# A layer with state-space mixing, dilated-window attention and product-key expert lookup

A Trainium2 kernel in raw Bass, and a series of changes to it. Each change is traced through the code, then its result is given.

The kernel runs one layer for 256 prompt tokens and 64 sample tokens, held feature-major in slices of one SBUF `arena`. SP streams weight tiles through a four-slot `ring`. The PE projects them into PSUM banks, ScalarE evacuates the banks, and DVE and Pool do the state-space scan over eight quads. Attention then loops over `NJ` = 4 heads of three dilation groups: scores go to banks 3 to 6, probabilities are transposed on the PE, cached keys and values arrive in two slots each, and the result gathers in bank 0. Merging, normalisation and expert lookup with indirect DMA follow. All order between engines comes from semaphores compared with constants or with counts computed from the loop indices; the PE raises some of these semaphores once at its start.

## The inputs

The reference program's inputs, by name, type and shape:

~~~text
x_prompt: float32 [1, 256, 2048]
x_sample: float32 [8, 8, 2048]
cache_kv_w128: float32 [8, 128, 2, 4, 128]
cache_kv_w512: float32 [8, 512, 2, 4, 128]
cache_kv_w2048: float32 [8, 2048, 2, 4, 128]
state_ssm: float32 [8, 64, 64, 2]
w_in: float32 [2048, 9728]
ssm_log_dt: float32 [64]
ssm_a_re: float32 [64, 64]
ssm_a_im: float32 [64, 64]
ssm_b_re: float32 [64, 64, 16]
ssm_b_im: float32 [64, 64, 16]
ssm_c_re: float32 [64, 16, 64]
ssm_c_im: float32 [64, 16, 64]
ssm_d: float32 [1024]
ssm_w_glu: float32 [1024, 1024]
w_branch_ssm: float32 [1024, 2048]
w_branch_attn: float32 [512, 2048]
w_out: float32 [2048, 2048]
ln1_g: float32 [2048]
ln1_b: float32 [2048]
peer_w_q: float32 [2048, 2048]
peer_sub_keys_1: float32 [128, 128]
peer_sub_keys_2: float32 [128, 128]
peer_u: float32 [16384, 2048]
peer_v: float32 [16384, 2048]
ln2_g: float32 [2048]
ln2_b: float32 [2048]
~~~

## The kernel

This version passes the check below. Parts that the changes do not touch are left out, as marked.

~~~python
from contextlib import ExitStack, contextmanager
import numpy as np
import concourse.bass as bass
from concourse import mybir
F32 = mybir.dt.float32
I32 = mybir.dt.int32
U32 = mybir.dt.uint32
ALU = mybir.AluOpType
ACT = mybir.ActivationFunctionType
AX = mybir.AxisListType
P = 128
D = 2048
KT = D // P
SEQ = 256
NB, NS = 8, 8
SAMPLE = NB * NS
T = SEQ + SAMPLE
PT = SEQ // P
TOK_TILES = [(0, P), (1, P), (2, SAMPLE)]
WS = 1024
QUADS = WS // P
STILES = 64 * 64 // P
PER_QUAD = STILES // QUADS
NFIN = 1 + NB
HD = 128
NG, NJ = 3, 4
WINDOWS, DILS = (128, 512, 2048), (1, 4, 16)
NHEAD = NG * NJ
QKV_TILES = 3 * NHEAD
CLASSES = (1, 4, NS)
CBLK = sum(CLASSES)
CSLOTS = 2
FAR = 1.0e30
PH, PK, PTOP = 8, 128, 16
EXPERTS = PH * PTOP
TILE_HEADS = (PH, PH, PH // 2)
CHUNK = 4
URING, VRING = 4, 8
ALPHA = 2.0 ** 0.25
EPS = 1e-5
NEG = -3.0e38
ROUND = 1.5 * 2.0 ** 23
TWO_PI_HI = 6.28125
TWO_PI_LO = 2.0 * float(np.pi) - TWO_PI_HI
PI_SAFE = 3.1415925
RING = 4
WSLOT = KT * P
PER_HEAD = 3 * NG
N_PRE = 8
N_SSM = N_PRE + 3 * QUADS
BODY = 4
FILL = 4
O_FILL = N_PRE + 2 * QUADS
N_X = QUADS + QKV_TILES
N_GLU = N_X + QUADS // 2
N_MERGE = N_GLU + 3 * KT
N_OUT = N_MERGE + KT
N_ALL = N_OUT + KT
assert N_SSM + (NJ - 1) * FILL == N_X
class Chain:
    def __init__(self, eng, sem):
        self.eng, self.sem, self.done, self.base, self.i, self.per = eng, sem, 0, 0, None, 0
    def link(self, ins):
        self.done += 1
        ins.then_inc(self.sem, 1)
        if self.i is None:
            self.eng.wait_ge(self.sem, self.done)
        else:
            self.eng.wait_ge(self.sem, self.i * self.per + self.done)
    @contextmanager
    def loop(self, steps, per):
        base = self.done
        with self.eng.Fori(0, steps) as i:
            self.i, self.per = i, per
            yield i
        assert self.done - base == per, (self.done - base, per)
        self.i, self.done = None, base + steps * per
class Region:
    def __init__(self, arena, lo, hi):
        self.arena, self.at, self.hi = arena, lo, hi
    def take(self, *shape):
        n = int(np.prod(shape))
        lo = self.at
        self.at += n + n % 2
        assert self.at <= self.hi, (self.at, self.hi, shape)
        v = self.arena[:, lo:lo + n]
        if len(shape) > 1:
            c = "abcd"[:len(shape)]
            v = v.rearrange(f"p ({' '.join(c)}) -> p {' '.join(c)}", **dict(zip(c[1:], shape[1:])))
        return v
def spread(ap, dim, n):
    shape = list(ap.shape)
    return ap.unsqueeze(dim).to_broadcast(shape[:dim] + [n] + shape[dim:])
def layer_kernel(nc, A, O):
    with ExitStack() as ctx:
        COLS = 53200
        arena = ctx.enter_context(nc.sbuf_tensor("arena", [P, COLS], F32))
        ps = ctx.enter_context(nc.psum_tensor("ps", [P, 8, 512], F32))
        def sem(name):
            return ctx.enter_context(nc.semaphore(name))
        r = Region(arena, 0, COLS)
        xT = r.take(KT, T)
        ring = r.take(RING, WSLOT)
        ident = r.take(P)
        lo_qkv = r.at
        qkv = r.take(QKV_TILES, T)
# ... lines 107 to 126 left out
        ypre = r.take(T)
        braw = r.take(2, P)
        craw = r.take(2, P)
        bbq = r.take(2, P)
# ... lines 131 to 142 left out
        r = Region(arena, lo_a, hi_rot)
        kc = r.take(CSLOTS, CBLK, P)
        vc = r.take(CSLOTS, CBLK, P)
        lo_qz = r.at
        qz0 = r.take(NB * 72)
        qz1 = r.take(NB * 264)
        qz2 = r.take(SAMPLE * 65)
        hi_qz = r.at
        qs = r.take(NG, T)
        vs = r.take(NG, T)
        pt1 = r.take(NG * PT, P)
        ptc = r.take(NG, SAMPLE)
        r = Region(arena, hi_rot, COLS)
        so = r.take(QUADS, T)
# ... lines 157 to 160 left out
        nsl = r.take(NG)
        vtok = r.take(PT, NG, P)
        vnew = r.take(NG, P)
        s0 = r.take(NG, P)
        sc = r.take(NG, P)
        sn = r.take(NG, SAMPLE)
        scn = arena[:, r.at - NG * (P + SAMPLE):r.at]
        st = r.take(3, 4)
        sig = r.take(2, T)
        s1 = r.take(NG, SEQ)
        pt0 = r.take(NG, P)
        ptn = r.take(NG, SAMPLE)
        assert r.at <= lo_fin
        r = Region(arena, lo_a, hi_rot)
        mT = r.take(KT, T)
        gsg = r.take(2, 2, T)
        gp = r.take(2, 2, T)
        sq = r.take(KT, T)
        var, rv, rs, nt = (r.take(T) for _ in range(4))
        ln1 = r.take(2, KT)
        onesm = r.take(P)
        r = Region(arena, lo_qkv, lo_a)
        htok = r.take(3, D)
        v16 = r.take(2, PTOP)
        i16 = r.take(2, PTOP)
# ... lines 186 to 229 left out
        idx_ready = sem("expert_indices")
        b_in, c_in = sem("b_in"), sem("c_in")
        bb_ready, bt_done, bt_ready = sem("b_scaled"), sem("b_transposed"), sem("b_staged")
        cc_ready = sem("c_staged")
        bu_ready, bu_free = sem("bu_ready"), sem("bu_free")
# ... lines 235 to 239 left out
        att_in = sem("attention_constants")
        kcs = [sem(f"k_cache_{k}") for k in range(CSLOTS)]
        vcs = [sem(f"v_cache_{k}") for k in range(CSLOTS)]
        k_used, v_used = sem("k_cache_used"), sem("v_cache_used")
        qz_zero, qs_ready, vs_ready, qz_ready = sem("qz_zero"), sem("qs"), sem("vs"), sem("qz")
        nsl_ready = sem("slopes_staged")
        vt_done, vt_ready = sem("v_transposed"), sem("v_token_major")
        sc0_done, sc1_done, scs_done = sem("scores_0"), sem("scores_1"), sem("scores_sample")
        mx, ex = sem("softmax_max"), sem("softmax_exp")
        p_ready = sem("probabilities")
        pt_done, pt_ready = sem("p_transposed"), sem("p_staged")
        o_done, o_ready = sem("attended"), sem("attention_out")
        sg_ready, merged = sem("gates_sigmoid"), sem("merged")
        ln_in = sem("ln1_in")
        resid, mean_done, cent, sq_ready, var_done = (
            sem("residual"), sem("mean"), sem("centred"), sem("squared"), sem("variance"))
        rv_ready, rs_ready, nrm, h_done = sem("rv"), sem("rsqrt"), sem("normed"), sem("h_feature")
        qh_ready, psc_done, sx_ready = sem("query_staged"), sem("subkey_scores"), sem("scores_out")
        packed = sem("sample_heads_packed")
        ht_done, ht_ready = sem("h_transposed"), sem("h_token_major")
        peer_in = sem("peer_small_in")
        gd_ready, ge_ready, topk_done = sem("gate_diff"), sem("gate_exp"), sem("topk")
        usem = [sem(f"u_rows_{k}") for k in range(URING)]
        vsem = [sem(f"v_rows_{k}") for k in range(VRING)]
        u_used, v_used2 = sem("u_rows_used"), sem("v_rows_used")
# ... lines 265 to 267 left out
        passed = sem("waits_passed")
        def hold(eng):
            eng.sem_inc(passed, 1)
        def slot(k):
            return ring[:, k, :].rearrange("p (k m) -> p k m", m=P)
        block = ctx.enter_context(nc.Block())
        @block.sync
        def _(sp):
            def load(k, src, cols=WSLOT):
                sp.dma_start(ring[:, k, 0:cols], src).then_inc(wsem[k], 16)
            def w(n, k=None):
                load(n % RING, A["w"][n])
# ... lines 280 to 283 left out
            for dst, name in ((s_dt, "log_dt"), (s_are, "a_re"), (s_aim, "a_im"),
                              (s_h0, "h0"), (mask, "mask"), (dskip, "dskip"), (ident, "ident")):
                sp.dma_start(dst, A[name]).then_inc(small_in, 16)
            for n in range(1, RING):
                w(n)
            sp.dma_start(braw, A["ssm_b"][0]).then_inc(b_in, 16)
            sp.dma_start(craw, A["ssm_c"][0]).then_inc(c_in, 16)
            for n in range(RING, N_PRE):
                sp.wait_ge(used, n - RING + 1)
                w(n)
            with sp.Fori(0, QUADS // BODY) as i:
                for k in range(3 * BODY):
                    q = i * BODY + k // 3
                    sp.wait_ge(used, i * (3 * BODY) + (N_PRE - RING + k + 1))
                    load(k % RING, A["w"][i * (3 * BODY) + (N_PRE + k)])
                    if k % 3 == 2:
                        sp.wait_ge(bb_ready, q + 1)
                        sp.dma_start(braw, A["ssm_b"][q + 1]).then_inc(b_in, 16)
                        sp.wait_ge(cc_ready, q + 1)
                        sp.dma_start(craw, A["ssm_c"][q + 1]).then_inc(c_in, 16)
            for n in range(N_SSM, N_SSM + RING - 1):
                sp.wait_ge(used, n - RING + 1)
                w(n)
            sp.wait_ge(fin_done, STILES + 2)
            sp.dma_start(O["ssm"], fin).then_inc(stored, 16)
            sp.wait_ge(g_ready, QUADS + 1)
            for dst, name in ((dist, "dist"), (slopes, "slopes")):
                sp.dma_start(dst, A[name]).then_inc(att_in, 16)
            sp.dma_start(dist_c[0:SAMPLE], A["dist_c"]).then_inc(att_in, 16)
            sp.dma_start(dist_n[0:SAMPLE], A["dist_n"]).then_inc(att_in, 16)
            def caches(j, bs, name, buf, sems, used_):
                for b in bs:
                    sp.wait_ge(used_, j * NB + (b + 1))
                    sp.dma_start(buf[:, b % CSLOTS], A[name][j * NB + b]).then_inc(sems[b % CSLOTS], 16)
            def keys(j, *bs):
                caches(j, bs, "k_cache", kc, kcs, k_used)
            def values(j, *bs):
                caches(j, bs, "v_cache", vc, vcs, v_used)
            def fill(j, x):
                sp.wait_ge(used, j * FILL + (N_SSM + x - RING + 1))
                load(x % RING, A["w"][j * FILL + (N_SSM + x)])
# ... lines 325 to 338 left out
            for j in range(NJ):
                sp.dma_start(O["kv"][:, 2 * NG * j:2 * NG * (j + 1), :],
                             qkv[:, PER_HEAD * j + NG:PER_HEAD * (j + 1), :]).then_inc(stored, 16)
            assert (N_MERGE - N_GLU - RING) % (2 * RING) == RING and 3 * KT % RING == 0
            with sp.Fori(0, (N_MERGE - N_GLU - RING) // RING) as i:
                for k in range(RING):
# ... lines 345 to 373 left out
        def _(pe):
            for s, n in ((y_done, 2), (k_used, CSLOTS), (v_used, CSLOTS), (psc_done, 2), (v_used2, VRING),
                         (bt_done, 1), (bu_ready, 1), (vt_done, 1), (pt_done, 1)):
                pe.sem_inc(s, n)
            def matmuls(out, lhs, rhs, n, skip=False):
                for k in range(n):
                    ins = pe.matmul(out, lhs(k), rhs(k), start=(k == 0), stop=(k == n - 1))
                return ins
            def project(k, bank):
                return matmuls(ps[:, bank, 0:T], lambda t: slot(k)[:, t, :], lambda t: xT[:, t, :], KT)
# ... lines 384 to 393 left out
            def tile(i, k):
                pe.wait_ge(wsem[k % RING], i * (3 * BODY // RING * 16) + 16 * ((N_PRE + k) // RING + 1))
                pe.wait_ge(evac, i * (3 * BODY) + (N_PRE + k - 1))
                project(k % RING, k % 2).then_inc(used, 1)
            def b_transposed(q):
                pe.wait_ge(bb_ready, q + 1)
                pe.wait_ge(bt_ready, q + 1)
                for part in range(2):
                    ins = pe.transpose(ps[:, 7, part * P:part * P + P], bbq[:, part, :], ident)
                ins.then_inc(bt_done, 1)
            def b_u(q, j, u):
                pe.wait_ge(bu_free, q * PER_QUAD + (j + 1))
                lo = 32 * j
                for part in range(2):
                    ins = pe.matmul(ps[:, 2 + 2 * (j % 2) + part, 0:T], btq[lo:lo + 32, part, :],
                                    u[lo:lo + 32, :], start=True, stop=True)
                ins.then_inc(bu_ready, 1)
            def c_h(q, j):
                lo = 32 * j
                pe.wait_ge(h_ready, q * PER_QUAD + (j + 3))
                for part in range(2):
                    ins = pe.matmul(ps[lo:lo + 32, 6, 0:T], ccq[:, part, lo:lo + 32], hs[:, j % 2, part, :],
                                    start=(part == 0), stop=(part == 1))
                ins.then_inc(y_done, 1)
# ... lines 418 to 440 left out
            def heads_tile(j, f):
                pe.wait_ge(wsem[f % RING], j * (16 * FILL // RING) + 16 * ((N_SSM + f) // RING + 1))
                pe.wait_ge(evac, j * FILL + (N_SSM + f))
                project(f % RING, 7).then_inc(used, 1)
            def fill_tile(j, x):
                if x % 2 == 1:
                    heads_tile(j, x // 2)
            def gate_tile(j, m):
                k = (N_X + m // 2) % RING
                if m % 2 == 0:
                    pe.wait_ge(wsem[k], 16 * ((N_X + m // 2) // RING + 1))
                if m == 0:
                    pe.wait_ge(g_ready, QUADS + 1)
                    pe.wait_ge(evac, N_X)
                else:
                    pe.wait_ge(sig_ready, m)
                s = slot(k)[:, (m % 2) * QUADS:(m % 2 + 1) * QUADS, :]
                matmuls(ps[:, 7, 0:T], lambda t: s[:, t, :], lambda t: gT[:, t, :],
                        QUADS).then_inc(used if m % 2 else glu_done, 1)
            def attention(j, between):
                pe.wait_ge(vs_ready, j + 1)
                pe.wait_ge(o_ready, j + 1)
                for a in range(PT):
                    for g in range(NG):
                        pe.transpose(ps[:, a, g * P:g * P + P], vs[:, g, a * P:a * P + P], ident)
                for g in range(NG):
                    ins = pe.transpose(ps[0:SAMPLE, 2, g * P:g * P + P], vs[:, g, SEQ:T], ident)
                ins.then_inc(vt_done, 1)
                pe.wait_ge(qs_ready, j + 1)
                for g in range(NG):
                    ins = pe.matmul(ps[:, 3, g * P:g * P + P], qs[:, g, 0:P],
                                    qkv[:, j * PER_HEAD + (NG + g), 0:P],
                                    start=(g == 0), stop=(g == NG - 1), skip_group_check=True)
                ins.then_inc(sc0_done, 1)
                for g in range(NG):
                    pe.matmul(ps[:, 4 + g // 2, (g % 2) * SEQ:(g % 2) * SEQ + SEQ], qs[:, g, P:SEQ],
                              qkv[:, j * PER_HEAD + (NG + g), 0:SEQ],
                              start=(g % 2 == 0), stop=(g > 0), skip_group_check=True)
                for g in range(NG):
                    ins = pe.matmul(ps[0:SAMPLE, 5, SEQ + g * SAMPLE:SEQ + (g + 1) * SAMPLE], qs[:, g, SEQ:T],
                                    qkv[:, j * PER_HEAD + (NG + g), SEQ:T],
                                    start=False, stop=(g == NG - 1), skip_group_check=True)
                ins.then_inc(sc1_done, 1)
                pe.wait_ge(qz_ready, j + 1)
                for b in range(NB):
                    pe.wait_ge(kcs[b % CSLOTS], j * (16 * NB // CSLOTS) + 16 * (b // CSLOTS + 1))
                    blk = 0
                    for g, qz in enumerate((qz0, qz1, qz2)):
                        for c in range(CLASSES[g]):
                            w = 64 * (b * CLASSES[g] + c)
                            ins = pe.matmul(ps[0:SAMPLE, 6, g * P:g * P + P], qz[:, w:w + 64],
                                            kc[:, b % CSLOTS, blk, :], start=(b == 0 and blk == 0),
                                            stop=(b == NB - 1 and blk == CBLK - 1), skip_group_check=True)
                            blk += 1
                    ins.then_inc(k_used, 1)
                    if b % 2 == 1:
                        between(j, b // 2)
                pe.wait_ge(p_ready, j * 3 + 1)
                for g in range(NG):
                    ins = pe.transpose(ps[:, 3, g * P:g * P + P], s0[:, g, :], ident)
                ins.then_inc(pt_done, 1)
                pe.wait_ge(p_ready, j * 3 + 2)
                pe.wait_ge(vt_ready, j + 1)
                for g in range(NG):
                    for a in range(PT):
                        t = g * PT + a
                        ins = pe.transpose(ps[:, (4, 2)[t // 4], (t % 4) * P:(t % 4) * P + P],
                                           s1[:, g, a * P:a * P + P], ident)
                ins.then_inc(pt_done, 1)
                pe.wait_ge(p_ready, j * 3 + 3)
                hold(pe)
                for g in range(NG):
                    pe.transpose(ps[:, 1, g * SAMPLE:(g + 1) * SAMPLE], sc[0:SAMPLE, g, :],
                                 ident[0:SAMPLE, 0:SAMPLE])
                for g in range(NG):
                    ins = pe.transpose(ps[0:SAMPLE, 1, (NG + g) * SAMPLE:(NG + g + 1) * SAMPLE], sn[0:SAMPLE, g, :],
                                       ident[0:SAMPLE, 0:SAMPLE])
                ins.then_inc(pt_done, 1)
                pe.wait_ge(pt_ready, j * 3 + 1)
                for g in range(NG):
                    pe.matmul(ps[:, 0, 0:P], vtok[:, 0, g, :], pt0[:, g, :],
                              start=(g == 0), stop=(g == NG - 1), skip_group_check=True)
                pe.wait_ge(pt_ready, j * 3 + 2)
                for t in range(NG * PT):
                    pe.matmul(ps[:, 0, P:SEQ], vtok[:, t % PT, t // PT, :], pt1[:, t, :],
                              start=False, stop=(t == NG * PT - 1), skip_group_check=True)
                pe.wait_ge(pt_ready, j * 3 + 3)
                hold(pe)
                for g in range(NG):
                    pe.matmul(ps[:, 0, SEQ:T], vnew[0:SAMPLE, g, :], ptn[0:SAMPLE, g, :],
                              start=False, stop=False, skip_group_check=True)
                for b in range(NB):
                    pe.wait_ge(vcs[b % CSLOTS], j * (16 * NB // CSLOTS) + 16 * (b // CSLOTS + 1))
                    blk = 0
                    for g in range(NG):
                        n = CLASSES[g]
                        for c in range(n):
                            lo, hi = b * NS + c, (b + 1) * NS
                            last = b == NB - 1 and blk == CBLK - 1
                            ins = pe.matmul(ps[:, 0, SEQ + lo:SEQ + hi:n], vc[:, b % CSLOTS, blk, :],
                                            ptc[:, g, lo:hi:n], start=False, stop=last, skip_group_check=True)
                            blk += 1
                    ins.then_inc(v_used, 1)
                    if b % 2 == 1:
                        between(j, NB // 2 + b // 2)
            with pe.Fori(0, NJ - 1) as j:
                attention(j, fill_tile)
            attention(NJ - 1, gate_tile)
            def merge_tile(i, k):
                p = 4 * (k % 2)
                def at(t):
                    n = 3 * k + t
                    pe.wait_ge(wsem[n % RING], i * (3 * 16) + 16 * (N_GLU // RING + n // RING + 1))
                    return slot(n % RING)
                s = at(0)
                pe.wait_ge(merged, i * 4 + (k + 1))
                matmuls(ps[:, p, 0:T], lambda t: s[:, t, :], lambda t: xT[:, t, :], KT).then_inc(used, 1)
                s = at(1)
# ... lines 559 to 587 left out
            for a, rows in TOK_TILES:
                for q in range(4):
# ... lines 590 to 592 left out
                    for t in range(4):
                        ins = pe.transpose(ps[0:rows, 4 + q, t * P:(t + 1) * P],
                                           xT[:, 4 * q + t, a * P:a * P + rows], ident)
                    ins.then_inc(ht_done, 1)
            pe.wait_ge(peer_in, 2 * 16)
            def subkey_scores(i, k):
                p = k % 2
                pe.wait_ge(qh_ready, i * RING + (k + 3))
                pe.wait_ge(sx_ready, i * RING + (k + 1))
                for a, rows in TOK_TILES:
                    ins = pe.matmul(ps[0:rows, 2 + p, a * PK:(a + 1) * PK], qh[:, p, a * P:a * P + rows],
                                    k12[:, p, :], start=(a == 0), stop=(a == 2), skip_group_check=True)
                ins.then_inc(psc_done, 1)
            with pe.Fori(0, KT // RING) as i:
# ... lines 607 to 639 left out
        def _(act):
# ... lines 641 to 649 left out
            def evacuate(dst, bank):
                act.activation(dst, ps[:, bank, 0:T], ACT.Copy).then_inc(evac, 1)
            for n in range(N_PRE):
                act.wait_ge(used, n + 1)
                evacuate(qkv[:, n, :], n % 2)
            def mag_row(i, j):
                act.wait_ge(h_ready, i * PER_QUAD + (j + 1))
                hold(act)
                act.activation(magx[:, j % 2, :], mask, ACT.Copy,
                               scale=mag[:, bass.ds(i * PER_QUAD + j, 1)]).then_inc(magx_ready, 1)
            def stage_b(q):
                act.wait_ge(bt_done, q + 2)
                act.wait_ge(bu_ready, q * PER_QUAD + 1)
                act.activation(btq, ps[:, 7, 0:2 * P].rearrange("p (a b) -> p a b", a=2),
                               ACT.Copy).then_inc(bt_ready, 1)
            def stage_u(q, k):
                act.wait_ge(used, q * 3 + (N_PRE + 1))
                act.wait_ge(ypre_ready, q + (0 if k else 1))
                hold(act)
                evacuate(uq[:, k % 2], 3 * k % 2)
            def stage_head(i, q, k, x):
                act.wait_ge(used, q * 3 + (N_PRE + x + 2))
                hold(act)
                evacuate(qkv[:, i * (2 * BODY) + (N_PRE + 2 * k + x), :], (3 * k + 1 + x) % 2)
            act.wait_ge(su_act, 1)
            stage_b(0)
            with act.Fori(0, QUADS // BODY) as i:
                stage_u(i * BODY, 0)
                for k in range(BODY):
# ... lines 679 to 682 left out
                    act.wait_ge(y_done, q * PER_QUAD + 2)
                    act.activation(ccq[:, 0, :], craw[:, 0, :], ACT.Copy)
                    act.activation(ccq[:, 1, :], craw[:, 1, :], ACT.Copy, scale=-1.0).then_inc(cc_ready, 1)
                    stage_head(i, q, k, 0)
                    mag_row(q, 2)
# ... lines 688 to 692 left out
                    act.wait_ge(ypre_ready, q + 2)
                    hold(act)
                    act.activation(gT[:, i * BODY + k, :], ypre, ACT.Gelu_apprx_tanh).then_inc(g_ready, 1)
            def heads_tile(j, f):
                act.wait_ge(used, j * FILL + (N_SSM + f + 1))
                hold(act)
                evacuate(qkv[:, j * FILL + (O_FILL + f), :], 7)
            def fill_tile(j, x):
                if x % 2 == 1:
                    heads_tile(j, x // 2)
            def gate_tile(j, m):
                if m % 2 == 0:
                    act.wait_ge(glu_done, m // 2 + 1)
                else:
                    act.wait_ge(used, N_X + m // 2 + 1)
                if m >= 2:
                    act.wait_ge(so_ready, m - 1)
                act.activation(sig[:, m % 2, :], ps[:, 7, 0:T], ACT.Sigmoid).then_inc(sig_ready, 1)
            def attention(j, between):
                act.wait_ge(evac, j * FILL + N_SSM)
                act.wait_ge(k_used, j * NB + 2)
                hold(act)
                act.activation(qs, qkv[:, bass.ds(j * PER_HEAD, NG), :], ACT.Copy, scale=HD ** -0.5).then_inc(qs_ready, 1)
                act.wait_ge(vt_done, j + 2)
                act.activation(vtok.rearrange("p a g d -> p a (g d)"), ps[:, 0:PT, 0:NG * P], ACT.Copy)
                act.activation(vnew[0:SAMPLE], ps[0:SAMPLE, 2, 0:NG * P].rearrange("p (g d) -> p g d", g=NG),
                               ACT.Copy).then_inc(vt_ready, 1)
                def exp(w, s, rows):
                    act.wait_ge(mx, j * 3 + (w + 1))
                    act.activation(s, s, ACT.Exp, bias=st[0:rows, w, 0:1], accum_out=st[0:rows, w, 1:2]).then_inc(ex, 1)
                exp(0, s0, P)
                exp(1, s1, P)
                for x in range(3):
                    between(j, x)
                exp(2, scn[0:SAMPLE], SAMPLE)
                between(j, 3)
                act.wait_ge(pt_done, j * 3 + 2)
                act.activation(pt0, ps[:, 3, 0:NG * P].rearrange("p (g d) -> p g d", g=NG), ACT.Copy).then_inc(pt_ready, 1)
                act.wait_ge(pt_done, j * 3 + 3)
                act.activation(pt1[:, 0:4, :], ps[:, 4, :].rearrange("p (g d) -> p g d", g=4), ACT.Copy)
                act.activation(pt1[:, 4:6, :], ps[:, 2, 0:2 * P].rearrange("p (g d) -> p g d", g=2),
                               ACT.Copy).then_inc(pt_ready, 1)
                act.wait_ge(pt_done, j * 3 + 4)
                blocks_ = ps[:, 1, 0:2 * NG * SAMPLE].rearrange("p (g d) -> p g d", g=2 * NG)
                act.activation(ptc, blocks_[:, 0:NG, :], ACT.Copy)
                act.activation(ptn[0:SAMPLE], blocks_[0:SAMPLE, NG:2 * NG, :], ACT.Copy).then_inc(pt_ready, 1)
                for x in range(4, NB):
                    between(j, x)
                act.wait_ge(v_used, j * NB + (NB + 2))
                hold(act)
                act.activation(qkv[:, bass.ds(j * PER_HEAD, 1), :], ps[:, 0:1, 0:T], ACT.Copy).then_inc(o_ready, 1)
            with act.Fori(0, NJ - 1) as j:
                attention(j, fill_tile)
            attention(NJ - 1, gate_tile)
            with act.Fori(0, KT // 4) as i:
                for k in range(4):
                    act.wait_ge(used, i * 12 + (N_GLU + 3 * k + 2))
                    act.wait_ge(merged, i * 4 + (k + 1))
                    b0 = 4 * (k % 2)
                    act.activation(gsg[:, k % 2], ps[:, b0:b0 + 2, 0:T], ACT.Sigmoid).then_inc(sg_ready, 1)
            for c in range(4):
                act.wait_ge(cent, c + 1)
# ... lines 755 to 762 left out
            for a, rows in TOK_TILES:
                for q in range(4):
                    act.wait_ge(ht_done, 4 * a + q + 1)
                    act.activation(htok[0:rows, a, q * 512:(q + 1) * 512], ps[0:rows, 4 + q, :],
                                   ACT.Copy).then_inc(ht_ready, 1)
            with act.Fori(0, KT // RING) as i:
                for k in range(RING):
                    p = k % 2
                    act.wait_ge(used, i * RING + (N_OUT + k + 1))
                    act.wait_ge(psc_done, i * RING + (k + 1))
                    act.activation(qh[:, p, :], ps[:, p, 0:T], ACT.Copy).then_inc(qh_ready, 1)
                    act.wait_ge(psc_done, i * RING + (k + 3))
                    hold(act)
                    act.activation(sx[:, 0:PT, i * RING + k, :],
                                   ps[:, 2 + p, 0:PT * PK].rearrange("p (a k) -> p a k", a=PT), ACT.Copy)
                    act.activation(sx[0:SAMPLE, PT, i * RING + k, :], ps[0:SAMPLE, 2 + p, PT * PK:3 * PK],
                                   ACT.Copy).then_inc(sx_ready, 1)
            def gate_exp(a):
                act.wait_ge(gd_ready, a + 1)
                g = gate[:, a, 0:TILE_HEADS[a] * PTOP]
                act.activation(g, g, ACT.Exp).then_inc(ge_ready, 1)
            def chunk_gelu(a, h, c):
                act.wait_ge(u_used, h * PTOP + (a * EXPERTS + CHUNK * (c + 1) + URING))
                act.activation(gel[:, c % 2, :], act_[:, c % 2, :],
                               ACT.Gelu_apprx_tanh).then_inc(gelu_ready, 1)
            def norm_sqrt(a, rows):
                act.wait_ge(l2_sq, a + 1)
                act.activation(lnr[0:rows, 1:2], lnr[0:rows, 0:1], ACT.Sqrt).then_inc(rs_ready, 1)
            gate_exp(0)
            for a, heads in enumerate(TILE_HEADS):
                for c in range(PTOP // CHUNK):
                    chunk_gelu(a, 0, c)
# ... lines 795 to 803 left out
        def _(pool):
# ... lines 805 to 807 left out
            def rotation(i, j):
                pool.wait_ge(h_ready, i * PER_QUAD + (j + 1))
                hold(pool)
                s = i * PER_QUAD + j
                dst = rotx[:, j % 2]
                pool.tensor_copy(dst[:, :, 0:SEQ], rot[:, :, s, :])
                pool.tensor_copy(dst[:, :, SEQ:T].rearrange("p c (b l) -> p c b l", b=NB),
                                 spread(rot[:, :, s, 0:NS], 2, NB)).then_inc(rotx_ready, 1)
            def keep_final(i, j):
                pool.wait_ge(h_ready, i * PER_QUAD + (j + 3))
                hold(pool)
                pool.tensor_copy(fin[:, i * PER_QUAD + j], hs[:, j % 2, :, SEQ - 1:T:NS]).then_inc(fin_done, 1)
            with pool.Fori(0, QUADS) as i:
                rotation(i, 0)
                rotation(i, 1)
                keep_final(i, 0)
                rotation(i, 2)
                keep_final(i, 1)
                rotation(i, 3)
                keep_final(i, 2)
                keep_final(i, 3)
            pool.wait_ge(fin_done, STILES + 2)
            chain.link(pool.memset(arena[:, lo_qz:hi_qz], 0.0))
            with pool.Fori(0, NJ) as j:
                pool.wait_ge(evac, j * FILL + N_SSM)
                pool.wait_ge(vt_done, j + 1)
                hold(pool)
                pool.tensor_copy(vs, qkv[:, bass.ds(j * PER_HEAD + 2 * NG, NG), :]).then_inc(vs_ready, 1)
                pool.wait_ge(qs_ready, j + 1)
                pool.wait_ge(k_used, j * NB + 2)
                hold(pool)
                pool.tensor_copy(qz0.rearrange("p (b w) -> p b w", b=NB)[:, :, 0:NS],
                                 qs[:, 0, SEQ:T].rearrange("p (b l) -> p b l", b=NB))
                z1 = qz1.rearrange("p (b w) -> p b w", b=NB)[:, :, 0:260].rearrange("p b (c v) -> p b c v", c=4)
                pool.tensor_copy(z1[:, :, :, 0:5:4],
                                 qs[:, 1, SEQ:T].rearrange("p (b e c) -> p b c e", b=NB, c=4))
                pool.tensor_copy(qz2.rearrange("p (n v) -> p n v", v=65)[:, :, 0], qs[:, 2, SEQ:T]).then_inc(qz_ready, 1)
            pool.wait_ge(pq_done, 1)
            pool.wait_ge(ht_done, 12)
            def gather(table, half, s, buf, used_, sems, h, n):
                pool.wait_ge(used_, h * PTOP + (n + 1))
                hold(pool)
                off = bass.IndirectOffsetOnAxis(half[:, n % 8:n % 8 + 1], 0)
                pool.indirect_dma_start(buf[s], None, A[table], off).then_inc(sems[s], 16)
            for a, heads in enumerate(TILE_HEADS):
                with chain.loop(heads, 2) as h:
                    pool.wait_ge(idx_ready, h + (a * PH + 1))
                    for e in range(PTOP):
                        half = idxs[:, e // 8, :].bitcast(I32)
                        if e % 8 == 0:
                            hold(pool)
                            chain.link(pool.tensor_copy(half, eidx[:, a, bass.ds(h * PTOP + e, 8)].bitcast(I32)))
                        n = a * EXPERTS + e
# ... lines 861 to 863 left out
        def _(dve):
# ... lines 865 to 869 left out
            TT, TS, STT = dve.tensor_tensor, dve.tensor_scalar, dve.scalar_tensor_tensor
# ... lines 871 to 942 left out
            def scale_b(q):
                quad = bass.ds(q * PER_QUAD, PER_QUAD)
                br = braw.rearrange("p c (j k) -> p c j k", j=PER_QUAD)
                t1 = m1[:, :, 0:P].rearrange("p c (j k) -> p c j k", j=PER_QUAD)
                t2 = m2[:, :, 0:P].rearrange("p c (j k) -> p c j k", j=PER_QUAD)
                dve.wait_ge(b_in, q * 16 + 16)
                TT(t1, br, spread(spread(fre_z[:, quad], 2, 32), 1, 2), ALU.mult)
                link(TT(t2, br, spread(spread(fim_z[:, quad], 2, 32), 1, 2), ALU.mult))
                dve.wait_ge(bt_done, q + 1)
                TT(bbq[:, 0, :], m1[:, 0, 0:P], m2[:, 1, 0:P], ALU.subtract)
                TT(bbq[:, 1, :], m1[:, 1, 0:P], m2[:, 0, 0:P], ALU.add).then_inc(bb_ready, 1)
                dve.wait_ge(bb_ready, q + 1)
            scale_b(0)
            with chain.loop(QUADS // BODY, BODY * (1 + 4 * PER_QUAD)) as i:
# ... lines 957 to 968 left out
            def gate_product(m):
                dve.wait_ge(sig_ready, m + 1)
                TT(so[:, m, :], gT[:, m, :], sig[:, m % 2, :], ALU.mult).then_inc(so_ready, 1)
            def attention(j, products):
                link(dve.tensor_copy(nsl, slopes[:, j, :]))
                def negative_max(w, s, rows):
                    dve.tensor_reduce(st[0:rows, w, 0:1], s, AX.XY if len(s.shape) == 3 else AX.X, ALU.max,
                                      negate=True).then_inc(mx, 1)
                def normalise(w, s, rows):
                    dve.wait_ge(ex, j * 3 + (w + 1))
                    link(dve.reciprocal(st[0:rows, w, 2:3], st[0:rows, w, 1:2]))
                    TS(s, s, st[0:rows, w, 2:3], None, ALU.mult).then_inc(p_ready, 1)
                dve.wait_ge(sc0_done, j + 1)
                dve.wait_ge(pt_done, j * 3 + 1)
                for g in range(NG):
                    ins = STT(s0[:, g, :], dist[:, g, P:SEQ], nsl[:, g:g + 1], ps[:, 3, g * P:(g + 1) * P],
                              ALU.mult, ALU.add)
                link(ins)
                negative_max(0, s0, P)
                dve.wait_ge(sc1_done, j + 1)
                for g in range(NG):
                    ins = STT(s1[:, g, :], dist[:, g, :], nsl[:, g:g + 1],
                              ps[:, 4 + g // 2, (g % 2) * SEQ:(g % 2 + 1) * SEQ], ALU.mult, ALU.add)
                link(ins)
                negative_max(1, s1, P)
                normalise(0, s0, P)
                normalise(1, s1, P)
                for m in products[:3]:
                    gate_product(m)
                dve.wait_ge(k_used, j * NB + (NB + 2))
                R = SAMPLE
                for g in range(NG):
                    STT(sc[0:R, g, :], dist_c[0:R, g, :], nsl[0:R, g:g + 1], ps[0:R, 6, g * P:(g + 1) * P],
                        ALU.mult, ALU.add)
                    ins = STT(sn[0:R, g, :], dist_n[0:R, g, :], nsl[0:R, g:g + 1], ps[0:R, 5, SEQ + g * R:SEQ + (g + 1) * R],
                              ALU.mult, ALU.add)
                link(ins)
                negative_max(2, scn[0:R], R)
                for m in products[3:4]:
                    gate_product(m)
                normalise(2, scn[0:R], R)
                for m in products[4:]:
                    gate_product(m)
# ... lines 1012 to 1080 left out
            TOPK_LINKS = 14
            def gates(a):
                dve.sem_inc(gd_ready, 1)
                dve.wait_ge(ge_ready, a + 1)
                heads = TILE_HEADS[a]
                gv = gate[:, a, 0:heads * PTOP].rearrange("p (h k) -> p h k", h=heads)
                gs = gsum[:, 0:heads]
                link(dve.tensor_reduce(gs, gv, AX.X, ALU.add))
                link(dve.reciprocal(gs, gs))
                link(TT(gv, gv, spread(gs, 2, PTOP), ALU.mult))
# ... lines 1091 to 1094 left out
            CHUNKS = PTOP // CHUNK
            def dot(a, h, c, k):
                dve.wait_ge(usem[k], h * (16 * CHUNKS) + 16 * (a * (EXPERTS // URING) + c + 1))
                dve.tensor_tensor_reduce(ub[k], ub[k], htok[:, a, :], 1.0, 0.0, ALU.mult,
                                         ALU.add, act_[:, c % 2, k:k + 1]).then_inc(u_used, 1)
            def weights(a, h, c):
                dve.wait_ge(gelu_ready, h * CHUNKS + (a * (EXPERTS // CHUNK) + c + 1))
                link(TT(wgt[:, c % 2, :], gel[:, c % 2, :], gate[:, a, bass.ds(h * PTOP + c * CHUNK, CHUNK)],
                        ALU.mult))
            def diagonal(a, h, c, k):
                dve.wait_ge(v_used2, h * PTOP + (a * EXPERTS + c * CHUNK + k + 1 + VRING - CHUNK))
                n = P if a < PT else SAMPLE
                TS(diag[:, k, 0:n], (ident if a < PT else pairs)[:, 0:n], wgt[:, c % 2, k:k + 1], None,
                   ALU.mult).then_inc(dg_ready, 1)
            def head_experts(a, h, first=False, between=None):
                for c in range(CHUNKS):
                    prev = (a, h, c - 1)
# ... lines 1112 to 1121 left out
            def second_norm(a, rows):
                R = slice(0, rows)
# ... lines 1124 to 1163 left out
def tiles_of(w, k, n):
    K, N = w.shape
    assert K == k * P
    return np.ascontiguousarray(w.reshape(k, P, N // n, n).transpose(2, 1, 0, 3))
def constants():
# ... lines 1169 to 1188 left out
    return {
        "ident": np.eye(P, dtype=f), "ones": np.full((P, P), 1.0 / D, f), "mask": mask.astype(f),
        "iota": np.tile(np.arange(PTOP, dtype=f), (P, 1)),
        "slopes": np.tile(slopes.reshape(NG, NJ).T.astype(f)[None], (P, 1, 1)),
        "dist": dist.astype(f), "dist_c": dist_c.astype(f), "dist_n": dist_n.astype(f),
    }
def lay_out(x):
# ... lines 1196 to 1214 left out
    def states(a):
        return np.moveaxis(a.reshape(STILES, P, *a.shape[2:]), 1, 0)
# ... lines 1217 to 1220 left out
    def blocks(re, im):
        both = np.stack([re, im], axis=2).reshape(QUADS, PER_QUAD, 2, 64, 2, 16)
        o = np.zeros((QUADS + 1, 2, 64, 2, PER_QUAD, 2, 16), np.float32)
        for half in range(2):
            o[:QUADS, half, :, :, :, half] = both[:, :, half].transpose(0, 2, 3, 1, 4)
        return o.reshape(QUADS + 1, P, 2, P)
# ... lines 1227 to 1236 left out
    out["ln2"] = np.stack([np.tile(x["ln2_g"], (P, 1)), np.tile(x["ln2_b"], (P, 1))])
# ... lines 1238 to 1240 left out
OUTS = {"y": (T, D), "kv": (P, 2 * NHEAD, T), "ssm": (P, STILES, 2, NFIN)}
def kernel(**inputs):
# ... lines 1243 to 1246 left out
    A = {k: nc.dram_tensor(f"in_{k}", v.shape, F32, kind="ExternalInput").ap() for k, v in arrays.items()}
    O = {k: nc.dram_tensor(f"out_{k}", s, F32, kind="ExternalOutput").ap() for k, s in OUTS.items()}
# ... lines 1249 to 1257 left out
~~~

## The check

Each version is built for the chip and then run in the instruction-level simulator with its race detector on. The run must end, and the outputs must be finite and agree with the reference within bounds. A version can fail by a data race (a PSUM bank conflict among them), a semaphore race, a deadlock, NaN or inf, wrong values, a read of memory that it has not written, or a refusal by the build. The simulator fills memory that was never written with NaN and refuses most reads of bytes that still belong to an earlier tile.

## Change 1, to the kernel above

This one passes the check and is taken as given; a later change starts from it.

~~~diff
--- before.py
+++ after.py
@@ -826,6 +826,13 @@
                 rotation(i, 3)
                 keep_final(i, 2)
                 keep_final(i, 3)
+            def spread_sample(src):
+                pool.tensor_copy(qz0.rearrange("p (b w) -> p b w", b=NB)[:, :, 0:NS],
+                                 src[:, 0].rearrange("p (b l) -> p b l", b=NB))
+                z1 = qz1.rearrange("p (b w) -> p b w", b=NB)[:, :, 0:260].rearrange("p b (c v) -> p b c v", c=4)
+                pool.tensor_copy(z1[:, :, :, 0:5:4],
+                                 src[:, 1].rearrange("p (b e c) -> p b c e", b=NB, c=4))
+                pool.tensor_copy(qz2.rearrange("p (n v) -> p n v", v=65)[:, :, 0], src[:, 2]).then_inc(qz_ready, 1)
             pool.wait_ge(fin_done, STILES + 2)
             chain.link(pool.memset(arena[:, lo_qz:hi_qz], 0.0))
             with pool.Fori(0, NJ) as j:
~~~

## Change 2, to the kernel above

~~~diff
--- before.py
+++ after.py
@@ -294,6 +294,9 @@
             with sp.Fori(0, QUADS // BODY) as i:
                 for k in range(3 * BODY):
                     q = i * BODY + k // 3
+                    if k % 3 == 0:
+                        sp.wait_ge(bb_ready, q + 1)
+                        sp.dma_start(braw, A["ssm_b"][q + 1]).then_inc(b_in, 16)
                     sp.wait_ge(used, i * (3 * BODY) + (N_PRE - RING + k + 1))
                     load(k % RING, A["w"][i * (3 * BODY) + (N_PRE + k)])
                     if k % 3 == 2:
~~~

The change adds, at the first weight tile of each quad, a wait on `bb_ready` and a load of `braw`, beside the existing load at the third tile. Two things are to be checked: whether each wait of `scale_b` on `b_in` at `q * 16 + 16` matches the loads issued by then, and whether no load writes `braw` while `scale_b` reads it.

Before the loop `braw` is loaded with block 0, which brings `b_in` to 16. In quad 0, tile `k` = 0 waits `bb_ready` >= 1 and loads block 1, for 32. Tile `k` = 2 waits the same `bb_ready` >= 1, already met, and loads block 1 again, for 48. Each quad thus adds 32, while the wait `q * 16 + 16` grows by 16. `scale_b(2)` asks for 48, which the second load of block 1 supplies, so the count no longer names a block.

Between the two loads of quad 0, SP waits on `used` (5, 6, 7) and on `bb_ready`, never on `b_in`. `bb_ready` = 1 shows that `scale_b(0)` read block 0, not that block 1 has landed. The Trainium skill's page "DMA: Bandwidth & Descriptors" says that one queue does not order the writes of two DMAs. The second write of `braw` is therefore unordered with the first, and can also land while `scale_b(1)`, released at 32, reads.

This write pair is a data race, met before the miscount, since 48 needs the second load. The pair carries equal bytes; the miscount could let `scale_b(2)` read block 1.

Verdict: it fails with a data race.

Result: the version failed with a data race.

~~~text
RaceCondition: Single-core race (core 0)
WRITE(arena) without proper synchronization with prior op WRITE(arena) that updates b_in to 32, but this WRITE only waited on b_in >= 16. Both are SDMA packets (numbered per (queue, engine) ring, over the whole run, in the order their producers registered them): prior is packets on HWDGE queue of SP (qSPDynamicHW) engines 0,1,2,3,4,5,6,7,8,9,10,11,12,13,14,15 (#21 on engine 0); current is packets on HWDGE queue of SP (qSPDynamicHW) engines 0,1,2,3,4,5,6,7,8,9,10,11,12,13,14,15 (#25 on engine 0): same ring (engine 0), but no packet from #21 up to (not including) #25 carries DMB or WB, and a bit [cut]
[cut]
~~~

## Change 3, on top of change 1

~~~diff
--- before.py
+++ after.py
@@ -170,6 +170,7 @@
         s1 = r.take(NG, SEQ)
         pt0 = r.take(NG, P)
         ptn = r.take(NG, SAMPLE)
+        osamp = r.take(P)
         assert r.at <= lo_fin
         r = Region(arena, lo_a, hi_rot)
         mT = r.take(KT, T)
@@ -249,6 +250,7 @@
         p_ready = sem("probabilities")
         pt_done, pt_ready = sem("p_transposed"), sem("p_staged")
         o_done, o_ready = sem("attended"), sem("attention_out")
+        os_ready = sem("sample_attention_staged")
         sg_ready, merged = sem("gates_sigmoid"), sem("merged")
         ln_in = sem("ln1_in")
         resid, mean_done, cent, sq_ready, var_done = (
@@ -481,7 +483,7 @@
                                     qkv[:, j * PER_HEAD + (NG + g), SEQ:T],
                                     start=False, stop=(g == NG - 1), skip_group_check=True)
                 ins.then_inc(sc1_done, 1)
-                pe.wait_ge(qz_ready, j + 1)
+                pe.wait_ge(qz_ready, j * 2 + 1)
                 for b in range(NB):
                     pe.wait_ge(kcs[b % CSLOTS], j * (16 * NB // CSLOTS) + 16 * (b // CSLOTS + 1))
                     blk = 0
@@ -526,23 +528,26 @@
                               start=False, stop=(t == NG * PT - 1), skip_group_check=True)
                 pe.wait_ge(pt_ready, j * 3 + 3)
                 hold(pe)
+                out = ps[0:SAMPLE, 3, NG * P:(NG + 1) * P]
                 for g in range(NG):
-                    pe.matmul(ps[:, 0, SEQ:T], vnew[0:SAMPLE, g, :], ptn[0:SAMPLE, g, :],
-                              start=False, stop=False, skip_group_check=True)
+                    pe.matmul(out, ptn[0:SAMPLE, g, :], vnew[0:SAMPLE, g, :],
+                              start=(g == 0), stop=False, skip_group_check=True)
+                pe.wait_ge(qz_ready, j * 2 + 2)
                 for b in range(NB):
                     pe.wait_ge(vcs[b % CSLOTS], j * (16 * NB // CSLOTS) + 16 * (b // CSLOTS + 1))
                     blk = 0
-                    for g in range(NG):
-                        n = CLASSES[g]
-                        for c in range(n):
-                            lo, hi = b * NS + c, (b + 1) * NS
-                            last = b == NB - 1 and blk == CBLK - 1
-                            ins = pe.matmul(ps[:, 0, SEQ + lo:SEQ + hi:n], vc[:, b % CSLOTS, blk, :],
-                                            ptc[:, g, lo:hi:n], start=False, stop=last, skip_group_check=True)
+                    for g, qz in enumerate((qz0, qz1, qz2)):
+                        for c in range(CLASSES[g]):
+                            w = 64 * (b * CLASSES[g] + c)
+                            ins = pe.matmul(out, qz[:, w:w + 64], vc[:, b % CSLOTS, blk, :], start=False,
+                                            stop=(b == NB - 1 and blk == CBLK - 1), skip_group_check=True)
                             blk += 1
                     ins.then_inc(v_used, 1)
                     if b % 2 == 1:
                         between(j, NB // 2 + b // 2)
+                pe.wait_ge(os_ready, j + 1)
+                hold(pe)
+                pe.transpose(ps[:, 0, SEQ:T], osamp[0:SAMPLE, :], ident[0:SAMPLE, 0:SAMPLE]).then_inc(o_done, 1)
             with pe.Fori(0, NJ - 1) as j:
                 attention(j, fill_tile)
             attention(NJ - 1, gate_tile)
@@ -736,9 +741,13 @@
                 blocks_ = ps[:, 1, 0:2 * NG * SAMPLE].rearrange("p (g d) -> p g d", g=2 * NG)
                 act.activation(ptc, blocks_[:, 0:NG, :], ACT.Copy)
                 act.activation(ptn[0:SAMPLE], blocks_[0:SAMPLE, NG:2 * NG, :], ACT.Copy).then_inc(pt_ready, 1)
-                for x in range(4, NB):
+                for x in range(4, NB - 1):
                     between(j, x)
                 act.wait_ge(v_used, j * NB + (NB + 2))
+                hold(act)
+                act.activation(osamp[0:SAMPLE, :], ps[0:SAMPLE, 3, NG * P:(NG + 1) * P], ACT.Copy).then_inc(os_ready, 1)
+                between(j, NB - 1)
+                act.wait_ge(o_done, j + 1)
                 hold(act)
                 act.activation(qkv[:, bass.ds(j * PER_HEAD, 1), :], ps[:, 0:1, 0:T], ACT.Copy).then_inc(o_ready, 1)
             with act.Fori(0, NJ - 1) as j:
@@ -841,14 +850,12 @@
                 hold(pool)
                 pool.tensor_copy(vs, qkv[:, bass.ds(j * PER_HEAD + 2 * NG, NG), :]).then_inc(vs_ready, 1)
                 pool.wait_ge(qs_ready, j + 1)
-                pool.wait_ge(k_used, j * NB + 2)
+                pool.wait_ge(v_used, j * NB + 2)
                 hold(pool)
-                pool.tensor_copy(qz0.rearrange("p (b w) -> p b w", b=NB)[:, :, 0:NS],
-                                 qs[:, 0, SEQ:T].rearrange("p (b l) -> p b l", b=NB))
-                z1 = qz1.rearrange("p (b w) -> p b w", b=NB)[:, :, 0:260].rearrange("p b (c v) -> p b c v", c=4)
-                pool.tensor_copy(z1[:, :, :, 0:5:4],
-                                 qs[:, 1, SEQ:T].rearrange("p (b e c) -> p b c e", b=NB, c=4))
-                pool.tensor_copy(qz2.rearrange("p (n v) -> p n v", v=65)[:, :, 0], qs[:, 2, SEQ:T]).then_inc(qz_ready, 1)
+                spread_sample(qs[:, :, SEQ:T])
+                pool.wait_ge(pt_ready, j * 3 + 3)
+                hold(pool)
+                spread_sample(ptc)
             pool.wait_ge(pq_done, 1)
             pool.wait_ge(ht_done, 12)
             def gather(table, half, s, buf, used_, sems, h, n):
~~~

The change accumulates sample attention token-major in bank 3, using `ptc` spread into the `qz` buffers, and transposes it back through `osamp`. Two things are to be checked: whether `qz_ready`, `pt_ready` and `v_used` keep each spread in `qz0`, `qz1` and `qz2` intact until its last matmul, and whether bank 3 is free from the first matmul into `out` until `osamp` is copied.

`v_used` and `k_used` start at 2, `pt_done` at 1. In head `j` Pool waits `v_used` >= 8j+2, all value blocks of the preceding head, writes the query spread and raises `qz_ready` to 2j+1 for the key matmuls. `spread_sample(ptc)` waits `pt_ready` 3j+3, which follows `pt_done` 3j+4, whose transposes follow `p_ready` 3j+3, which DVE raises after `k_used` 8j+10. Every key matmul has then read its spread. Value matmuls wait for 2j+2, and both spreads fill the same columns, so the zeros stay.

`out` is columns 384 to 511 of bank 3. ScalarE's copy of that bank to `pt0` raises `pt_ready` to 3j+1, awaited before `out` begins. `start=(g == 0)` opens 3 + 8·13 = 107 matmuls, and `between` writes only bank 7. The `osamp` copy waits `v_used` 8j+10.

The PE issues `between` 7 before waiting `os_ready`, and ScalarE raises `os_ready` before its own `between` 7, so no circle forms. The next head's bank 3 writes follow that wait, and `o_done` orders the copy to `qkv`.

Verdict: it passes the check.

Result: the version passed the check.

## Change 4, on top of change 3

~~~diff
--- before.py
+++ after.py
@@ -536,11 +536,13 @@
                 for b in range(NB):
                     pe.wait_ge(vcs[b % CSLOTS], j * (16 * NB // CSLOTS) + 16 * (b // CSLOTS + 1))
                     blk = 0
-                    for g, qz in enumerate((qz0, qz1, qz2)):
-                        for c in range(CLASSES[g]):
-                            w = 64 * (b * CLASSES[g] + c)
-                            ins = pe.matmul(out, qz[:, w:w + 64], vc[:, b % CSLOTS, blk, :], start=False,
-                                            stop=(b == NB - 1 and blk == CBLK - 1), skip_group_check=True)
+                    for g in range(NG):
+                        n = CLASSES[g]
+                        for c in range(n):
+                            lo, hi = b * NS + c, (b + 1) * NS
+                            last = b == NB - 1 and blk == CBLK - 1
+                            ins = pe.matmul(ps[:, 0, SEQ + lo:SEQ + hi:n], vc[:, b % CSLOTS, blk, :],
+                                            ptc[:, g, lo:hi:n], start=False, stop=last, skip_group_check=True)
                             blk += 1
                     ins.then_inc(v_used, 1)
                     if b % 2 == 1:
~~~

The change makes the cached-value matmuls read `ptc` and write `ps[:, 0, SEQ:T]`, leaving the `vnew` matmuls, the `osamp` copy and the final transpose as they were. Two things are to be checked: whether `out` holds every term of the sample attention when `osamp` is copied, and whether `ps[:, 0, SEQ:T]` holds the complete sum when `o_done` rises.

`out` is still opened by the three `vnew` matmuls, `start=(g == 0)`. The 8·13 = 104 cached-value matmuls now name `ps[:, 0, SEQ:T]`. They still raise `v_used` eight times a head, so ScalarE's wait at 8j+10 is met and the `osamp` copy is ordered after all of them. What it copies is the new-token product alone. `normalise(2, scn[0:R], R)` scaled `sc` and `sn` by one common sum, so the cached share is absent from `osamp`.

`ps[:, 0, SEQ:T]` holds the cached terms when the PE passes `pe.wait_ge(os_ready, j + 1)`. Then `pe.transpose(ps[:, 0, SEQ:T], osamp[0:SAMPLE, :], ...)` writes the same 64 columns. A transpose here replaces: in the same head the transposes of `s0` land on bank 3 columns that the score matmuls filled, and `pt0` is read from them as probabilities alone.

The cached sums are overwritten before `o_done` rises. ScalarE copies a bank 0 whose sample columns lack every cached term into `qkv`, in all four heads. Prompt columns 0 to 255 are untouched, and the sample tokens get wrong values.

Verdict: it gives wrong values.

Result: the version gave wrong values.

~~~text
output 0 (1, 256, 2048): relative error 1.622e-06 (under 2e-2 is asked for); farthest at (0, 193, 1520): 2.106006145477295 for 2.1060163974761963
output 1 (8, 8, 2048): relative error 8.578e-02 (under 2e-2 is asked for); farthest at (1, 2, 420): 0.5679396986961365 for -0.03794664889574051
output 2 (1, 128, 2, 4, 128): relative error 8.257e-07 (under 2e-2 is asked for); farthest at (0, 86, 0, 0, 94): 2.6361188888549805 for 2.63611102104187
output 3 (1, 256, 2, 4, 128): relative error 8.240e-07 (under 2e-2 is asked for); farthest at (0, 146, 0, 1, 97): 2.4726719856262207 for 2.4726643562316895
output 4 (1, 256, 2, 4, 128): relative error 8.251e-07 (under 2e-2 is asked for); farthest at (0, 93, 0, 3, 69): 2.197862148284912 for 2.1978533267974854
[cut]
~~~
